# A change to a kernel

A Trainium2 kernel in raw Bass. Each change is traced through the code before it is run; then its result is given, and at the end why.

## The inputs

From the reference program:

~~~python
D_MODEL = 1024
BATCH = 1
SEQ = 256
DEPTH = 1
CONV_WIDTH = 512
CONV_K = 31
HGRN_HEADS = 4
HGRN_DK = 128
HGRN_DV = 128
HGRN_KW = HGRN_HEADS * HGRN_DK
HGRN_VW = HGRN_HEADS * HGRN_DV
CHUNK = 64
MEM_LEN = 256
XA_HEADS = 4
XA_HEAD_DIM = D_MODEL // XA_HEADS
N_GROUPS = 4
EXPERTS_PER_GROUP = 8
N_EXPERTS = N_GROUPS * EXPERTS_PER_GROUP
TOP_K = 2
D_FF = 512
EPS = 1e-6
ROUTER_BIAS_SCALE = 0.01
_COLS = (CONV_WIDTH, CONV_WIDTH, HGRN_KW, HGRN_KW, HGRN_VW, HGRN_VW, D_MODEL, D_MODEL)
IN_COLS = sum(_COLS)
SPLITS = [sum(_COLS[:i]) for i in range(1, len(_COLS))]
DEPTH_2 = 2
GRID_W = 64
CTX_LEN = 256
HEAD_DIM = 64
NA_HEADS = D_MODEL // 2 // HEAD_DIM
NA_WIN_ROWS = 8
NA_WIN_COLS = 16
DIFF_HEAD_DIM = 64
DIFF_V_DIM = 2 * DIFF_HEAD_DIM
DIFF_HEADS = D_MODEL // 2 // DIFF_V_DIM
NA_WIDTH = NA_HEADS * HEAD_DIM
DIFF_QK_WIDTH = DIFF_HEADS * 2 * DIFF_HEAD_DIM
DIFF_V_WIDTH = DIFF_HEADS * DIFF_V_DIM
ATTN_OUT_WIDTH = NA_WIDTH + DIFF_V_WIDTH
CONV_WIDTH_2 = 3
def setup_inputs(seed=0):
    out = dict(first_inputs(seed))
    for name, value in second_inputs(seed + 1).items():
        if name != "x":
            out[name + "_2"] = value
    return out
def setup_inputs(seed=0):
    import zlib
    import numpy as np
    out = dict(_drawn_inputs(seed))
    spreads = {}
    factors = {'norm_mix_g': 2.85,
     'conv_ln_b': 13.709,
     'hgrn_onorm_g': 5.743,
     'norm_xa_g': 8.0,
     'norm_mem_g': 3.864,
     'router_group_b': 64.0,
     'router_expert_b': 21.376,
     'na_rpb_2': 4.899,
     'conv_b': 8.0,
     'conv_ln_g': 8.0,
     'norm_ffn_g': 8.0}
    for name, (base, spread) in spreads.items():
        noise = np.random.default_rng([zlib.crc32(name.encode()), seed]).standard_normal(out[name].shape)
        drawn = base * np.exp(spread * noise) if base else spread * noise
        out[name] = jnp.asarray(drawn.astype(out[name].dtype))
    for name, factor in factors.items():
        out[name] = (out[name] * factor).astype(out[name].dtype)
    return out
~~~

## The kernel

This version passes the check below. Parts that the changes do not touch are left out, as marked.

~~~python
from contextlib import ExitStack
import concourse.bass as bass
from concourse import mybir
F32 = mybir.dt.float32
U32 = mybir.dt.uint32
I32 = mybir.dt.int32
F32R = mybir.dt.float32r
ALU = mybir.AluOpType
ACT = mybir.ActivationFunctionType
AX = mybir.AxisListType
P = 128
T = 256
TT = T // P
D = 1024
KC = D // P
# ... lines 16 to 21 left out
GROUPS, PER_GROUP = 4, 8
EXPERTS = GROUPS * PER_GROUP
FF = 512
PLACES = 64
# ... lines 26 to 28 left out
NMOD = 9
NAH, HD = 8, 64
DH = 4
GRID = 64
# ... lines 33 to 73 left out
def program(nc, x_in, mem, norm_mix_g, w_in, conv_w, conv_b, conv_ln_g, conv_ln_b, conv_w_out, hgrn_lb_logits,
# ... lines 75 to 80 left out
    with ctx:
# ... lines 82 to 85 left out
        with ExitStack() as between:
            x_split, w_split, d_split, h_split = (
                between.enter_context(nc.sbuf_tensor(name, shape, F32R))
                for name, shape in (("x_split", [P, 2, KC, T]), ("w_split", [P, 2, 2, 2, KC, P]), ("d_split", [P, 2, 2, D]),
                                    ("h_split", [P, 2, 2, T])))
        with ExitStack() as between:
            xs, wp, hs = (
                between.enter_context(nc.sbuf_tensor(name, shape, F32R))
                for name, shape in (("xs", [P, KC, 2, T]), ("wp", [P, SLOTS, 2, KC, P]), ("hs", [P, 8, 2, T])))
        ht = sb("ht", [P, KC, KEYS])
        scratch = sb("scratch", [P, SCRATCH])
        ring = sb("ring", [P, RING, UNIT])
        x = sb("x", [P, TT, D])
        side = sb("side", [P, 2, TT * D])
        cx = side[:, 0, :].rearrange("p (t d) -> p t d", t=TT)
        xn = side[:, 1, :].rearrange("p (t d) -> p t d", t=TT)
        gate_b = sb("gate_b", [P, D])
# ... lines 103 to 112 left out
        router_w = sb("router_w", [P, KC, GROUPS + EXPERTS])
        router_b = sb("router_b", [P, GROUPS + EXPERTS])
        comb = sb("comb", [P, TT, EXPERTS])
        mod = sb("mod", [P, 2, NMOD, 2, KC])
        mod_scale = sb("mod_scale", [P, 8, KC])
        silu_c = sb("silu_c", [P, KC, 32])
        small = sb("small", [P, 96])
        lbc = sb("lbc", [P, 2, CC])
        subln = sb("subln", [P, 1])
        zero = sb("zero", [P, 1])
# ... lines 123 to 126 left out
        lo = ctx.enter_context(nc.psum_tensor("lo", [P, 4, 512], F32))
        hi = ctx.enter_context(nc.psum_tensor("hi", [P, 4, 512], F32))
        ident, flip8, rot = mats[:, 0, :], mats[:, 1, :], mats[:, 2, :]
        def part(at, *shape):
            n = 1
            for s in shape:
                n *= s
            v = scratch[:, at:at + n]
            if len(shape) == 1:
                return v
            if len(shape) == 2:
                return v.rearrange("p (a b) -> p a b", a=shape[0])
            return v.rearrange("p (a b c) -> p a b c", a=shape[0], b=shape[1])
# ... lines 140 to 151 left out
        dve_chain, act_chain = sem("dve_chain"), sem("act_chain")
# ... lines 153 to 155 left out
        norm_sq, norm_std, norm_xn = sem("norm_sq"), sem("norm_std"), sem("norm_xn")
# ... lines 157 to 177 left out
        def down_units(f, p):
            return tuple(U_FFN[f] + (5, 11, 15)[p] + j for j in range(2))
# ... lines 180 to 233 left out
        cg_sig, upad, acc = part(0, CC, T), part(1024, CC, 286), part(2168, CC, T)
        qT, kT, cum = part(3192, CC, T), part(4216, CC, T), part(5240, CC, T)
        eb = [part(6264, CC, T), part(0, CC, T)]
        qk = [part(7288, CC, T), part(1024, CC, T)]
        grT = part(8312, CC, T)
        vtok = side[:, 1, 0:TT * CW].rearrange("p (t n) -> p t n", t=TT)
        gcT, grT2 = part(9336, KC, T), part(11384, KC, T)
        ST = ht[:, 0:CC, 0:T].rearrange("p h (t s) -> p h t s", t=TT)
        S01 = ht[:, CC:CC + 2, 0:T].rearrange("p a (b s) -> p a b s", b=2)
        oN = part(4216, CC, T)
# ... lines 244 to 246 left out
        xq, xk, xv = part(4096, KC, T), part(6144, KC, T), part(0, TT, D)
        xp, xpt, xo = part(2048, XH, TT, T), part(12 * D, 2, 2, T), part(4096, KC, T)
        sg, ub, sq = part(12288, 2, T), part(12800, 2, T), part(13312, 2, T)
        rstd_x, rstd_c = part(13824, T), part(14080, T)
        lg = part(4096, TT, GROUPS + EXPERTS)
        hg, onehot, weighted, back = part(0, KC, 2 * PLACES), part(1024, TT, 2, PLACES), part(1280, TT, 2, PLACES), part(1536, T)
        ex_sg, ex_h, ex_hT, ex_y = part(2048, FF), part(2560, FF), part(3072, 4, 2 * PLACES), part(5120, D)
        place, chosen, count = part(4608, TT, EXPERTS + 2), part(4736, TT, EXPERTS), part(4800, TT, EXPERTS)
        before_me, numbers = part(13440, P), part(13440 + P, PLACES)
        dn_w = part(0, 2, UNIT)
        dn_sg, dn_h = (side[:, 1, 4 * T * a:4 * T * a + 4 * T].rearrange("p (f t) -> p f t", f=4) for a in range(2))
        mrow = (part(13440 + P + PLACES, 2 * T), tmp[:])
        fold = desc[:, PER_GROUP:PER_GROUP + 4]
        qe, qo, kaT, va = part(0, CC, T), part(1024, CC, T), part(2048, CC, KEYS), part(4096, 4, CW)
        qbe, qbo, kbT, vb = part(6144, CC, T), part(7168, CC, T), part(8192, CC, KEYS), part(10240, 4, CW)
        ap_, apt = part(12288, 4, KEYS), htpart(3072, 4, T)
        rawq, rawk = part(12288, CC, T), part(13312, CC, T)
        rtmp = htpart(2048, CC, T)
        dO, dsq = part(0, CC, T), part(1024, CC, T)
        bias = side[:, :, :].rearrange("p a (h n) -> p (a h) n", n=T)
        mergeT = htpart(0, KC, T)
# ... lines 268 to 273 stand in the diff
        rope_loaded = sem("rope_loaded")
        lev_diff, lev_exp, lev_qk, lev_s, lev_kept = (sem("lev_" + n) for n in ("diff", "exp", "qk", "s", "kept"))
        rms_sq, rms_ms, rms_std = (sem("rms_" + n) for n in ("sq", "ms", "std"))
        fm_turned, fm_copied, mix_mm, mix_math, cn_act = (sem(n) for n in ("fm_turned", "fm_copied", "mix_mm", "mix_math", "cn_act"))
        xa_q, xa_k, xa_v, xa_v1, xa_s, xa_nm, xa_e, xa_p, xa_t, xa_pt, xa_pv, xa_o = (
            sem("xa_" + n) for n in ("q", "k", "v", "v1", "s", "nm", "e", "p", "t", "pt", "pv", "o"))
        rt_mm, rt_comb, rt_flag, act_in, act_out = (sem(n) for n in ("rt_mm", "rt_comb", "rt_flag", "act_in", "act_out"))
        ex_onehot, ex_weighted, ex_gathered, ex_hg, ex_sgd, ex_hd, ex_turned, ex_hTd, ex_back_turned, ex_back, ex_yd, ex_done = (
            sem("ex_" + n) for n in ("onehot", "weighted", "gathered", "hg", "sg", "h", "turned", "hT", "back_turned", "back", "y", "done"))
        dn_loaded, dn_gu, dn_sgd, dn_hd, dn_down, dn_added = (sem("dn_" + n) for n in ("loaded", "gu", "sg", "h", "down", "added"))
        moe_done = sem("moe_done")
        md_copied, md_turned, md_cols, md_scales = (sem("md_" + n) for n in ("copied", "turned", "cols", "scales"))
        ffn_gu, ffn_dn = sem("ffn_gu"), sem("ffn_dn")
        piece_hi, piece_lo, piece_done = (sem("piece_" + n) for n in ("hi", "lo", "done"))
        g_half, g_sum, g_silu, u_sum, h_mul, h_hi, h_lo = (sem(n) for n in ("g_half", "g_sum", "g_silu", "u_sum", "h_mul", "h_hi", "h_lo"))
        ev_half, ev_done, sq_done, st_done, sd_done, rs_done = (sem(n) for n in ("ev_half", "ev_done", "sq_done", "st_done", "sd_done", "rs_done"))
        un_done, xn_hi, xn_lo = sem("un_done"), sem("xn_hi"), sem("xn_lo")
# ... lines 291 to 299 left out
        def _(sp):
            sp.dma_start(x[:], x_in[0].rearrange("(t p) d -> p t d", p=P)).then_inc(x_loaded, 16)
            def load(n, halves, i=None):
                if i is not None:
                    sp.wait_ge(unit_used[n % RING], i + n // RING)
                elif n >= RING:
                    sp.wait_ge(unit_used[n % RING], n // RING)
                for dst, src in halves():
                    sp.dma_start(dst, src).then_inc(unit_loaded[n % RING], 16)
            def split(v, s, half):
                return (v[:, 0:half], s[:, 0:half]), (v[:, half:2 * half], s[:, half:2 * half])
            def cols_unit(n, w, at, i=None, step=0):
                def halves():
                    cut = slice(at, at + 512) if i is None else bass.ds(i * step + at, 512)
# ... lines 314 to 317 left out
            def mod_units(m):
                for j in range(2):
                    cols_unit(u_mod(m) + j, mod_w_2[m // NMOD], D * (m % NMOD) + 512 * j)
# ... lines 321 to 335 left out
            with sp.Fori(0, EXPERTS // 2) as i:
# ... lines 337 to 340 left out
            sp.wait_ge(rt_flag, 2)
            with sp.If(sp.value_load(overflow[0:1, 0:1], min_val=0, max_val=1)):
                with sp.Fori(0, EXPERTS) as e:
                    sp.wait_ge(dn_added, e + 1)
# ... lines 345 to 348 left out
            def ffn_units(f, l, j):
                wg, wu, wd = ffn_w_gate_2[l, j], ffn_w_up_2[l, j], ffn_w_down_2[l, j]
                def gate_up(n, c, i=None):
                    def halves():
                        v = unit_of(n).rearrange("p (a k n) -> p a k n", a=2, k=KC)
                        cut = bass.ds(c * FCHUNK if i is None else i * (4 * FCHUNK) + c * FCHUNK, FCHUNK)
                        return tuple((v[:, a], w[:, cut].rearrange("(k p) n -> p k n", p=P)) for a, w in ((0, wg), (1, wu)))
                    load(n, halves, i)
                def down(n, c, chunks, i=None):
                    def halves():
                        size = chunks * FCHUNK
                        cut = bass.ds(c * FCHUNK if i is None else i * (4 * FCHUNK) + c * FCHUNK, size)
                        return split(as_rows(n), wd[cut, :].rearrange("(k p) n -> p k n", p=P), chunks)
# ... lines 362 to 386 left out
        def _(pool):
            for dst, src in ((masks, k_masks), (desc[:], k_desc), (scratch[:, 13440:13440 + P + PLACES], k_rank)):
                pool.dma_start(dst, src).then_inc(consts_loaded, 16)
# ... lines 390 to 399 left out
            for dst, src in ((cos, k_rope[:, 0, :]), (sin, k_rope[:, 1, :]), (window, k_window), (lam_in, diff_lambda_2[0].partition_broadcast(P))):
                pool.dma_start(dst, src).then_inc(rope_loaded, 16)
            pool.wait_ge(xn_hi, 4 * KC)
            for t in range(TT):
                for r in range(2):
                    for a in range(T // GRID):
                        src = bass.AP(rpb_pad.tensor, (7 + a - 2 * t - r) * P, [[1, GRID], [15 * P, NAH], [1, GRID]])
                        pool.dma_start(bias[GRID * r:GRID * r + GRID, t::2, GRID * a:GRID * a + GRID], src).then_inc(bias_loaded, 16)
# ... lines 408 to 410 left out
        def _(act):
# ... lines 412 to 414 left out
            def norm_stats(r, src, turned=0, ready=None, squares=xn):
                link(act.activation(small[:, 82:83], eps[:], ACT.Sqrt))
                if turned:
                    act.wait_ge(norm_turned, turned)
                for t in range(TT):
                    if ready:
                        act.wait_ge(ready[0], TT * ready[1] - TT + t + 1)
                    act.activation(squares[:, t, :], src[:, t, :], ACT.Square, accum_out=ss[:, t:t + 1]).then_inc(norm_sq, 1)
                    act.wait_ge(norm_sq, TT * r + t + 1)
                    act.activation(std[:, t:t + 1], ss[:, t:t + 1], ACT.Sqrt, bias=eps[:], scale=1.0 / D).then_inc(norm_std, 1)
            def norm_out(i, off, scale, shift=None):
                for c in range(4, KC):
                    act.wait_ge(norm_turned, 4 * i + c // 2 + 1)
                    act.activation(ht[:, c, off:off + T] if off is not None else merged[:, c, :], hi[:, c // 2, (c % 2) * T:(c % 2 + 1) * T], ACT.Identity,
                                   scale=scale[:, c:c + 1], bias=shift[:, c:c + 1] if shift is not None else 0.0
# ... lines 430 to 445 left out
            norm_stats(0, x, 0)
# ... lines 447 to 454 left out
            def mod_cols(m):
                act.wait_ge(md_turned, m + 1)
                act.activation(mod[:, m // NMOD, m % NMOD].rearrange("p v c -> p (v c)"), hi[:, m % 4, 0:2 * KC], ACT.Copy).then_inc(md_cols, 1)
            for j in range(10):
                if j in (1, 2, 3, 5):
                    src, dst, fun, done = {1: (lo[:, 2:4, :], cg_sig, ACT.Sigmoid, mix_cg), 2: (lo[:, 0:2, :], qT, ACT.Silu, mix_q),
                                           3: (lo[:, 2:4, :], cum, ACT.Sigmoid, mix_f), 5: (lo[:, 2:4, :], grT, ACT.Silu, mix_g)}[j]
                    wait_used(act, u_in(j))
                    act.activation(dst, src, fun).then_inc(done, 1)
                elif j == 4:
                    act.wait_ge(mix_fk, 1)
                    act.activation(eb[0], qk[0], ACT.Ln).then_inc(mix_ln_f, 1)
                elif j >= 6:
# ... lines 468 to 495 left out
            def round_up(n, w, dst, step, it=None):
                wait_unit(act, n, it)
                if it is not None or step > 2:
                    act.wait_ge(ffn_gu, step - 2)
                act.activation(dst, w, ACT.Copy).then_inc(gs_hi, 1)
            def round_down(n, w, b, step, it=None):
                wait_unit(act, n, it)
                if it is not None or step > 2:
                    act.wait_ge(ffn_dn, step - 2)
# ... lines 505 to 514 left out
            norm_stats(1, x, 4, (x_ready, 1))
# ... lines 516 to 521 left out
            norm_stats(2, cx, squares=part(8192, TT, D))
# ... lines 523 to 550 left out
            norm_stats(3, x, 12, (x_ready, 2))
            norm_out(3, 0, col(R_FFN, KC))
            act.wait_ge(fm_turned, 1)
            act.activation(cT, hi[:, :, :], ACT.Copy).then_inc(fm_copied, 1)
            act.wait_ge(fm_copied, 1)
            act.activation(part(8192, KC, T), cT, ACT.Square).then_inc(rms_sq, 1)
            act.wait_ge(rms_ms, 3)
            act.activation(rstd_c, hi[:, 0, 0:T], ACT.Sqrt, bias=eps[:], scale=P / D).then_inc(rms_std, 1)
            act.wait_ge(act_in, 1)
            act.activation(part(4200, TT, GROUPS), part(4192, TT, GROUPS), ACT.Exp).then_inc(act_out, 1)
            act.wait_ge(act_in, 2)
            act.activation(small[:, 34:36], small[:, 32:34], ACT.Exp).then_inc(act_out, 1)
            for h in range(2):
                act.activation(ex_y[:, h * 512:h * 512 + 512], zero[:].broadcast_to([P, 512]), ACT.Copy).then_inc(ex_yd, 1)
            act.activation(back, zero[:].broadcast_to([P, T]), ACT.Copy).then_inc(ex_back, 1)
            with act.Fori(0, EXPERTS // 2) as i:
# ... lines 567 to 577 left out
            act.wait_ge(rt_flag, 2)
            with act.If(act.value_load(overflow[0:1, 0:1], min_val=0, max_val=1)):
                with act.Fori(0, EXPERTS) as e:
# ... lines 581 to 583 left out
            def round_piece(q):
                for n, _, _ in source(q):
                    wait_unit(act, n)
                if q >= SLOTS:
                    act.wait_ge(piece_done, q - SLOTS + 1)
                parts = source(q)
                for n, w, k in parts:
                    act.activation(wp[:, q % SLOTS, 0, k:k + w.shape[1], :], w, ACT.Copy).then_inc(piece_hi, 2 // len(parts))
            def round_next(q):
                if follows(q + SLOTS):
                    round_piece(q + SLOTS)
            def norm_hi(use, c, shift, dst, src):
                act.wait_ge(un_done, KC * use + c + 1)
                act.activation(dst, src, ACT.Identity, bias=shift[:, c:c + 1], scale=1.0).then_inc(xn_hi, 1)
# ... lines 598 to 600 left out
            def up_tile(f, s):
# ... lines 602 to 607 left out
                act.wait_ge(g_sum, n + 1)
# ... lines 609 to 612 left out
            def squares(use, d, e):
# ... lines 614 to 617 left out
                src = cT if use == 0 else xT
                act.activation(sq[:, d % 2], src[:, d], ACT.Square).then_inc(sq_done, 1)
                if d == KC - 2:
                    link(act.activation(small[:, 82:83], eps[:], ACT.Sqrt))
            def deviation(use):
# ... lines 623 to 625 left out
                act.activation(rstd_x if use else rstd_c, lo[:, 3, 0:T], ACT.Sqrt, bias=eps[:], scale=P / D).then_inc(sd_done, 1)
            def downs(f, p, use=None, meanwhile=None):
                for d in range(KC):
# ... lines 629 to 631 left out
                    if use is not None:
                        squares(use, d, E_FFN[f] + KC * p)
# ... lines 634 to 636 left out
                elif use is not None:
# ... lines 638 to 642 left out
                        between(s)
                    if s in EARLY:
                        downs(f, EARLY.index(s))
                downs(f, 2, use, meanwhile)
            def normed(use, shift):
                for c in range(KC):
# ... lines 649 to 659 stand in the diff
                    act.activation(xT, hi[:, :, :], ACT.Copy).then_inc(fm_copied, 1)
                    act.wait_ge(fm_copied, 2)
                    act.wait_ge(xn_lo, KC)
                    act.activation(un, xT, ACT.Square).then_inc(rms_sq, 1)
                elif s == 6:
                    act.wait_ge(rms_ms, 4)
                    act.activation(rstd_x, hi[:, 0, 0:T], ACT.Sqrt, bias=eps[:], scale=P / D).then_inc(rms_std, 1)
            def first_shifted(d):
                act.wait_ge(piece_done, up_q(0, FTILES - 1, 1) + 1)
                norm_hi(1, d, mod[:, 0, 0, 0], xs[:, d, 0], un[:, d])
            ffn(0, 0, first_shifted, residual_columns)
            def context_shifted(d):
                act.wait_ge(piece_done, up_q(1, FTILES - 1, 1) + 1)
                norm_hi(2, d, mod[:, 0, 3, 1], ht[:, d, T:KEYS], un[:, d])
            ffn(1, 1, context_shifted)
            for c in range(KC):
                norm_hi(3, c, mod[:, 0, 3, 0], ht[:, c, 0:T], ht[:, c, 0:T])
# ... lines 677 to 722 left out
            for q in range(Q_ATTO, Q_ATTO + SLOTS):
                round_piece(q)
            for d in range(KC):
                round_next(Q_ATTO + d)
                squares(2, d, E_ATTO)
            deviation(2)
            normed(4, mod[:, 0, 6, 0])
            ffn(2, 3)
            normed(5, mod[:, 1, 0, 0])
            ffn(3, 4)
            normed(6, mod[:, 1, 3, 0])
# ... lines 734 to 754 left out
            for d in range(KC):
                round_next(Q_CMO + d)
                squares(5, d, E_CMO)
            deviation(5)
            normed(7, mod[:, 1, 6, 0])
            def output_squares(d):
                if d:
                    act.wait_ge(fm_turned, 2 + d)
                    for t in range(TT):
                        c = (d - 1) // 2 * P
                        act.activation(cT[:, d - 1, t * P:t * P + P], lo[:, 2 * t + (d - 1) % 2, c:c + P], ACT.Square,
# ... lines 766 to 770 left out
            act.activation(std[:], ss[:], ACT.Sqrt, bias=eps[:], scale=1.0 / D).then_inc(rms_std, 1)
        @block.tensor
        def _(pe):
            def mm(dst, lhsT, rhs, start=True, stop=True, **kw):
                return pe.matmul(dst, lhsT, rhs, start=start, stop=stop, **kw)
            def keep_busy(bank, n):
                for _ in range(n):
                    mm(bank[:, 0:3 * P], ident, mats[:].rearrange("p a n -> p (a n)"), skip_group_check=True)
            def to_features(n, dst, rhs, chunks, last=True):
                for f in range(4):
                    for k in range(chunks):
                        ins = mm(dst(f), as_cols(n)[:, k, f * P:f * P + P], rhs(k), k == 0, k == chunks - 1)
# ... lines 783 to 797 left out
            def normed(i):
                pe.wait_ge(norm_ready, KC * (i + 1))
# ... lines 800 to 809 left out
            normed(0)
# ... lines 811 to 912 left out
            keep_busy(hi[:, 0], 3)
# ... lines 914 to 916 left out
            keep_busy(lo[:, 0], 5)
# ... lines 918 to 930 left out
            def down_step(step, total, j, i, n, buf):
                pe.wait_ge(ds_lo, total)
                for k in range(2):
                    for t in range(TT):
                        for xh, wh in halves:
                            ins = mm(buf(t, j), x_split[:, xh, 2 * i + k, t * P:t * P + P], d_split[:, step % 2, wh, k * 512:k * 512 + 512],
# ... lines 937 to 940 left out
            keep_busy(lo[:, 0], 5)
            norm(1)
            keep_busy(lo[:, 0], 7)
# ... lines 944 to 950 left out
            keep_busy(lo[:, 0], 5)
# ... lines 952 to 991 left out
            keep_busy(lo[:, 0], 5)
            norm(3)
            keep_busy(lo[:, 0], 1)
            normed(3)
            for t in range(TT):
                for k in range(KC):
                    ins = mm(lo[:, 0, t * 64:t * 64 + GROUPS + EXPERTS], ht_tile(k, t), router_w[:, k, :], k == 0, k == KC - 1)
# ... lines 999 to 1005 left out
            keep_busy(hi[:, 1], 4)
            pe.wait_ge(rms_sq, 3)
            for c in range(KC):
                ins = mm(hi[:, 0, 0:T], means[:, 1, :], part(8192, KC, T)[:, c, :], c == 0, c == KC - 1)
            ins.then_inc(rms_ms, 1)
            keep_busy(hi[:, 1], 6)
            pe.wait_ge(rt_comb, 1)
            ranks, counts = lo[:, 1, 0:TT * EXPERTS].rearrange("p (t n) -> p t n", t=TT), lo[:, 1, TT * EXPERTS:(TT + 1) * EXPERTS]
            mm(ranks[:, 0, :], before_me, chosen[:, 0, :])
            mm(ranks[:, 1, :], before_me, chosen[:, 1, :], True, False)
            mm(ranks[:, 1, :], means[:, 0, :], chosen[:, 0, :], False, True)
            for t in range(TT):
                ins = mm(counts, means[:, 0, :], chosen[:, t, :], t == 0, t == 1)
            ins.then_inc(rt_mm, 1)
            pe.wait_ge(rms_std, 3)
            for t in range(TT):
                for h in range(2):
                    ins = mm(hi[:, 2 * t + h, :], zero[:].broadcast_to([P, P]), x[:, 0, 0:512], True, False, skip_group_check=True)
# ... lines 1024 to 1037 left out
            with pe.Fori(0, EXPERTS // 2) as i:
                def places(e, n, bank, lhsT, k, rhs, chunks):
                    ins = mm(lo[PLACES * e:PLACES * e + PLACES, bank, :], lhsT[:, k, PLACES * e:PLACES * e + PLACES], rhs,
                             k == 0, k == chunks - 1, tile_position=(0, PLACES * e))
# ... lines 1042 to 1077 left out
            pe.wait_ge(ex_yd, EXPERTS + 2)
            pe.wait_ge(ex_back, EXPERTS // 2 + 1)
            scatter(True).then_inc(ex_done, 1)
            pe.wait_ge(rt_flag, 2)
            with pe.If(pe.value_load(overflow[0:1, 0:1], min_val=0, max_val=1)):
                with pe.Fori(0, EXPERTS) as e:
# ... lines 1084 to 1089 left out
                        ins.then_inc(dn_gu, 1)
                    w = dn_w[:, 0, :].rearrange("p (k n) -> p k n", k=4)
                    pe.wait_ge(dn_loaded, e * 48 + 48)
                    for f in range(4):
                        pe.wait_ge(dn_hd, e * 4 + (f + 1))
                        for t in range(TT):
# ... lines 1096 to 1101 stand in the diff
                if k < len(freed(q)):
                    ins.then_inc(unit_used[freed(q)[k] % RING], 1)
                ins = mm(dst[:, 0:T], wp[:, q % SLOTS, 1, k, :], rhs[:, k, 0], False, k == n - 1, skip_group_check=True)
                if k == n - 1:
                    ins.then_inc(piece_done, 1)
            def piece(q, dst, n, rhs):
                pe.wait_ge(piece_lo, 2 * q + 2)
                for k in range(n):
                    step(q, dst, k, n, rhs)
            def first_three(q, use):
                if use != 1:
                    keep_busy(lo[:, 0], 5)
                pe.wait_ge(piece_lo, 2 * q + 6)
                for k in range(KC):
# ... lines 1116 to 1129 stand in the diff
                        pe.wait_ge(sd_done, stats + 1)
                    for a in range(2):
                        if s + a > 1:
                            piece(up_q(f, s, a), lo[:, 2 * (s % 2) + a, :], KC, xs)
            def squared(use, d):
                if d == KC - 1:
                    keep_busy(lo[:, 0], 2)
# ... lines 1137 to 1144 left out
            def first_two_downs(f, q, e, n):
                pe.wait_ge(h_lo, FTILES * f + FTILES - 1)
                pe.wait_ge(ev_done, e - 2)
                pe.wait_ge(piece_lo, 2 * q + 4)
                for d in range(2):
                    for k in range(n - 1):
                        step(q + d, hi[:, d, :], k, n, hs)
                pe.wait_ge(h_lo, FTILES * f + FTILES)
                for d in range(2):
                    step(q + d, hi[:, d, :], n - 1, n, hs)
# ... lines 1155 to 1186 left out
            def residual_columns(s):
# ... lines 1188 to 1193 left out
                elif s == 5:
                    pe.wait_ge(rms_sq, 4)
                    for c in range(KC):
                        ins = mm(hi[:, 0, 0:T], means[:, 1, :], un[:, c, :], c == 0, c == KC - 1)
                    ins.then_inc(rms_ms, 1)
                elif s == 8:
# ... lines 1200 to 1202 left out
            keep_busy(lo[:, 0], 8)
# ... lines 1204 to 1230 left out
            keep_busy(hi[:, 0], 9)
# ... lines 1232 to 1258 left out
            for h in range(NAH):
# ... lines 1260 to 1262 left out
                elif h == NAH - 1:
# ... lines 1264 to 1287 left out
            keep_busy(lo[:, 0], 10)
# ... lines 1289 to 1298 left out
            for i in range(3, 3 * KC):
                if i >= 4:
                    pe.wait_ge(cm_out, i - 3)
                piece(Q_CM + i, lo[:, i % 4, :], KC, xs)
# ... lines 1303 to 1309 left out
        def _(dve):
            link = Link(dve, dve_chain)
            tt, ts, stt = dve.tensor_tensor, dve.tensor_scalar, dve.scalar_tensor_tensor
# ... lines 1313 to 1317 left out
            def norm_rows(r, src):
                for t in range(TT):
                    rstd_of(r, t)
                    ts(xn[:, t, :], src[:, t, :], rstd[:, t:t + 1], None, ALU.mult).then_inc(norm_xn, 1)
            def norm(i, r, src, off, scale, shift=None, meanwhile=None):
                norm_rows(r, src)
# ... lines 1324 to 1352 left out
            tt(small[:, 0:CC], col(R_LB, CC), col(R_LB + CC, CC), ALU.subtract).then_inc(cols_ready, 1)
# ... lines 1354 to 1363 left out
            ts(kT, qk[0], -1.0, 1.0, ALU.mult, ALU.add).then_inc(mix_fk, 1)
# ... lines 1365 to 1371 left out
            for c in range(CC):
                ts(acc[:, c, :], upad[:, c, 0:T], col(R2_TAPS + c, 1, 1), col(R_CONVB + c), ALU.mult, ALU.add).then_inc(conv_step, 1)
# ... lines 1374 to 1383 left out
            def diff(v):
                e = eb[v % 2]
                if v <= LEVELS:
                    c, o, half = halves(cum, v), halves(e, v), 1 << (v - 1)
                    edge = c[:, :, 0, half - 1:half].broadcast_to([P, CC * T // (2 * half), half])
                    link(tt(o[:, :, 0, :], edge, c[:, :, 0, :], ALU.subtract))
                    if v < LEVELS:
                        ins = tt(o[:, :, 1, :], c[:, :, 1, :], edge, ALU.subtract)
                    else:
                        ins = dve.tensor_copy(o[:, :, 1, :], c[:, :, 1, :])
                else:
# ... lines 1395 to 1400 left out
                    link(tt(chunk(e, 0), both.broadcast_to([P, CC, CHUNK]), chunk(cum, 0), ALU.subtract))
                    link(tt(chunk(e, 1), last(1).broadcast_to([P, CC, CHUNK]), chunk(cum, 1), ALU.subtract))
                    link(dve.tensor_copy(chunk(e, 2), chunk(cum, 2)))
                    ins = tt(chunk(e, 3), chunk(cum, 3), last(2).broadcast_to([P, CC, CHUNK]), ALU.add)
                ins.then_inc(lev_diff, 1)
                dve.wait_ge(lev_diff, v)
            def keep(v):
                dve.wait_ge(lev_s, v + 1)
                ps = lo[:, 2 * (v % 2):2 * (v % 2) + 2, :].rearrange("p a (b t s) -> p (a b) t s", b=2, t=TT)
                dve.copy_predicated(ST, masks[:, v, :].bitcast(U32).unsqueeze(1).unsqueeze(1).broadcast_to([P, CC, TT, P]), ps).then_inc(lev_kept, 1)
# ... lines 1411 to 1433 left out
            tt(acc, acc, hi[:, 0, 0:T].unsqueeze(1).broadcast_to([P, CC, T]), ALU.subtract).then_inc(mix_math, 1)
# ... lines 1435 to 1437 left out
            tt(acc, acc, eb[1][:, 1, :].unsqueeze(1).broadcast_to([P, CC, T]), ALU.mult).then_inc(mix_math, 1)
# ... lines 1439 to 1441 left out
            stt(oN, oN, col(R_ONORM), grT, ALU.mult, ALU.mult).then_inc(mix_math, 1)
# ... lines 1443 to 1450 left out
            def rest_up(w, dst, hi_half, step):
                dve.wait_ge(gs_hi, step)
                tt(dst, w, hi_half.bitcast(F32), ALU.subtract).then_inc(gs_lo, 1)
            def rest_down(w, b, step):
                dve.wait_ge(ds_hi, step)
                tt(d_split[:, b, 1], w, d_split[:, b, 0].bitcast(F32), ALU.subtract).then_inc(ds_lo, 1)
            def rest_x(rows, use):
                for h in range(2):
                    dve.wait_ge(xs_hi, 2 * use + h + 1)
                    half = slice(4 * h, 4 * h + 4)
                    tt(x_split[:, 1, half], rows[:, half], x_split[:, 0, half].bitcast(F32), ALU.subtract).then_inc(xs_lo, 1)
# ... lines 1462 to 1491 left out
            for l in range(2):
                for v in range(2):
                    m = mod[:, l, :, v, :]
                    ins = tt(m, m, cols[:, 2 + l, 0:NMOD * KC].rearrange("p (m c) -> p m c", c=KC), ALU.add)
                    link(ins)
            for l in range(2):
                for m in (2, 8):
                    link(ts(mod[:, l, m], mod[:, l, m], 0.5, None, ALU.mult))
            uses = [(0, 0, 1, 1), (0, 0, 1, 0), (0, 1, 4, 0), (0, 1, 4, 1), (0, 2, 7, 0), (1, 0, 1, 0), (1, 1, 4, 0), (1, 2, 7, 0)]
            for k, (l, j, m, v) in enumerate(uses):
                ins = stt(mod_scale[:, k, :], mod[:, l, m, v, :], 1.0, col(R_NG2 + (3 * l + j) * KC, KC), ALU.add, ALU.mult)
            ins.then_inc(md_scales, 1)
# ... lines 1504 to 1507 left out
            for h in range(XH):
# ... lines 1509 to 1511 left out
                ts(nm, mx, -XD ** -0.5, None, ALU.mult).then_inc(xa_nm, 1)
# ... lines 1513 to 1515 left out
            for h in range(XH):
# ... lines 1517 to 1519 left out
                for t in range(TT):
                    ts(xp[:, h, t, :], xp[:, h, t, :], r[:, t:t + 1], None, ALU.mult).then_inc(xa_p, 1)
# ... lines 1522 to 1531 left out
            lgs = lo[:, 0, 0:128].rearrange("p (t n) -> p t n", t=TT)[:, :, 0:GROUPS + EXPERTS]
            link(tt(lg, lgs, router_b[:].unsqueeze(1).broadcast_to([P, TT, GROUPS + EXPERTS]), ALU.add))
# ... lines 1534 to 1537 left out
            ghot, shifted, gexp = part(4184, TT, GROUPS), part(4192, TT, GROUPS), part(4200, TT, GROUPS)
            inside, hot1, hot2, rest = (part(4208 + 16 * k, TT, PER_GROUP) for k in range(4))
            both, prod = part(4272, TT, PER_GROUP), part(4288, TT, PER_GROUP * GROUPS)
            def first_best(dst, v, best, n):
                link(tt(dst, v, best.broadcast_to([P, TT, n]), ALU.is_equal))
                link(tt(dst, dst, desc[:, PER_GROUP - n:PER_GROUP].unsqueeze(1).broadcast_to([P, TT, n]), ALU.mult))
                link(dve.tensor_reduce(pick, dst, AX.X, ALU.max))
                link(tt(dst, dst, pick.broadcast_to([P, TT, n]), ALU.is_equal))
            link(dve.tensor_reduce(gmax, groups, AX.X, ALU.max))
            tt(shifted, groups, gmax.broadcast_to([P, TT, GROUPS]), ALU.subtract).then_inc(act_in, 1)
            first_best(ghot, groups, gmax, GROUPS)
            prod4 = prod.rearrange("p t (g j) -> p t g j", g=GROUPS)
            for t in range(TT):
                link(tt(prod4[:, t], experts[:, t], ghot[:, t].unsqueeze(2).broadcast_to([P, GROUPS, PER_GROUP]), ALU.mult))
# ... lines 1552 to 1554 left out
            link(stt(rest, hot1, -3.0e38, inside, ALU.mult, ALU.add))
            link(dve.tensor_reduce(m2, rest, AX.X, ALU.max))
            first_best(hot2, rest, m2, PER_GROUP)
            tt(small[:, 32:34].unsqueeze(2), m2, m1, ALU.subtract).then_inc(act_in, 1)
# ... lines 1559 to 1562 left out
            link(ts(small[:, 36:38], small[:, 34:36], 1.0, None, ALU.add))
# ... lines 1564 to 1567 left out
            link(tt(hot1, hot1, w1.broadcast_to([P, TT, PER_GROUP]), ALU.mult))
            link(tt(hot2, hot2, w2.broadcast_to([P, TT, PER_GROUP]), ALU.mult))
            link(tt(both, hot1, hot2, ALU.add))
            comb4 = comb[:, :, :].rearrange("p t (g j) -> p t g j", g=GROUPS)
            for t in range(TT):
                ins = tt(comb4[:, t], ghot[:, t].unsqueeze(2).broadcast_to([P, GROUPS, PER_GROUP]),
                         both[:, t].unsqueeze(1).broadcast_to([P, GROUPS, PER_GROUP]), ALU.mult)
                if t == 0:
                    link(ins)
            link(ins)
            ts(chosen, comb[:, :, :], 0.0, float(CW), ALU.is_gt, ALU.mult).then_inc(rt_comb, 1)
            link(dve.memset(place, -1.0))
            dve.wait_ge(rt_mm, 2)
            ranks = lo[:, 1, 0:TT * EXPERTS].rearrange("p (t n) -> p t n", t=TT)
# ... lines 1582 to 1588 stand in the diff
            def one_hots(at):
                tt(onehot, numbers4, place[:, :, at].unsqueeze(3).broadcast_to([P, TT, 2, PLACES]), ALU.is_equal).then_inc(ex_onehot, 1)
            def gathered(i=None):
                for j in range(2):
                    dve.wait_ge(ex_gathered, j + 1 if i is None else i * 2 + (j + 3))
                    tt(hg[:, 4 * j:4 * j + 4, :], lo[:, 2 + j, :].rearrange("p (c s) -> p c s", c=4),
                       col(R_FFN + 4 * j, 4).unsqueeze(2).broadcast_to([P, 4, 2 * PLACES]), ALU.mult).then_inc(ex_hg, 1)
            one_hots(slice(0, 2))
# ... lines 1597 to 1602 stand in the diff
                tt(weighted, onehot, comb[:, :, bass.ds(i * 2, 2)].unsqueeze(3).broadcast_to([P, TT, 2, PLACES]), ALU.mult).then_inc(ex_weighted, 1)
                dve.wait_ge(ex_weighted, i + 1)
                one_hots(bass.ds(i * 2 + 2, 2))
                for e in range(2):
                    wait_used(dve, U_MOE + 2 + e, i)
                dve.wait_ge(ex_sgd, i + 1)
                tt(ex_h, ex_sg, lo[:, 1, :], ALU.mult).then_inc(ex_hd, 1)
# ... lines 1610 to 1620 stand in the diff
                        dve.wait_ge(dn_sgd, e * 4 + (f + 1))
                        tt(dn_h[:, f, :], dn_sg[:, f, :], lo[:, f, T:2 * T], ALU.mult).then_inc(dn_hd, 1)
                    dve.wait_ge(dn_down, e + 1)
                    dve.wait_ge(dn_added, e + 1)
                    for t in range(TT):
                        for h in range(2):
                            xr = x[:, t, h * 512:h * 512 + 512]
# ... lines 1628 to 1633 stand in the diff
                parts = source(q)
                for n, w, k in parts:
                    tt(wp[:, q % SLOTS, 1, k:k + w.shape[1], :], w, wp[:, q % SLOTS, 0, k:k + w.shape[1], :].bitcast(F32), ALU.subtract
                       ).then_inc(piece_lo, 2 // len(parts))
            def rest_next(q):
                if follows(q + 3) and (q >= Q_ATTO or q + 3 < Q_ATTO):
# ... lines 1640 to 1648 stand in the diff
                dve.wait_ge(rs_done, use + 1)
            def normed(use, src, scale, shift, rstd_of_all, meanwhile=()):
                for c in range(KC + 1):
                    if c < KC:
                        scaled(un[:, c], src, c, scale, rstd_of_all)
                    if c in meanwhile:
                        rest_piece(meanwhile.index(c))
                    if c:
                        norm_lo(use, c - 1, shift)
            def hidden_lo(f, s):
                dve.wait_ge(h_hi, FTILES * f + s + 1)
                tt(hs[:, s % 8, 1], ub[:, s % 2], hs[:, s % 8, 0].bitcast(F32), ALU.subtract).then_inc(h_lo, 1)
            def both_halves(bank):
                return lo[:, bank, :].rearrange("p (a t) -> p t a", a=2)
            def up_tile(f, s):
                n = FTILES * f + s
                dve.wait_ge(g_half, n + 1)
                tt(sg[:, s % 2], lo[:, 2 * (s % 2), 0:T], sg[:, s % 2], ALU.add).then_inc(g_sum, 1)
# ... lines 1667 to 1676 left out
            def added(q, e, d, dst, g, late):
                dve.wait_ge(piece_done, q + d + 1)
                stt(dst[:, d], hi[:, d % 4, 0:T], g[:, d:d + 1], dst[:, d], ALU.mult, ALU.add).then_inc(ev_half, 1)
# ... lines 1680 to 1682 left out
                stt(dst[:, d], hi[:, d % 4, T:2 * T], g[:, d:d + 1], dst[:, d], ALU.mult, ALU.add).then_inc(ev_done, 1)
                if late:
                    rest_next(q + d)
            def ffn(f, dst, g, meanwhile=None, between=None):
# ... lines 1687 to 1690 left out
                    if s in EARLY:
                        p = EARLY.index(s)
                        for d in range(KC):
                            added(down_q(f, p, 0), E_FFN[f] + KC * p, d, dst, g, False)
                        hidden_lo(f, s)
                for d in range(KC):
# ... lines 1697 to 1704 stand in the diff
            for t in range(TT):
                ins = stt(x[:, t, :], x[:, t, :], rstd[:, t:t + 1], gate_b[:], ALU.mult, ALU.mult).then_inc(xg_ready, 1)
            def first_scaled(s):
                if s == 7:
                    dve.wait_ge(rms_std, 4)
                    link(dve.reciprocal(rstd_x, rstd_x))
                elif 9 <= s <= 16:
                    scaled(un[:, s - 9], xT, s - 9, mod_scale[:, 1], rstd_x)
            ffn(0, cT, mod[:, 0, 2, 1], lambda d: norm_lo(1, d, mod[:, 0, 0, 0]), first_scaled)
            def context_scaled(s):
                if s == 2:
                    inverse(0, rstd_c)
                elif 9 <= s <= 16:
                    scaled(un[:, s - 9], cT, s - 9, mod_scale[:, 3], rstd_c)
            rest_piece(Q_FFN[1] + 3)
            ffn(1, xT, mod[:, 0, 2, 0], None, context_scaled)
            inverse(1, rstd_x)
            for c in range(KC):
                scaled(ht[:, c, 0:T], xT, c, mod_scale[:, 2], rstd_x)
# ... lines 1724 to 1729 left out
            tt(bias, bias, window.unsqueeze(1).broadcast_to([P, 2 * NAH, T]), ALU.add).then_inc(na_bias, 1)
            cosb, sinb = (a.unsqueeze(1).broadcast_to([P, CC, T]) for a in (cos, sin))
# ... lines 1732 to 1746 left out
            link(tt(lam, small[:, 42:43], small[:, 43:44], ALU.subtract))
            link(ts(lam, lam, LAM_INIT, None, ALU.add))
            def na_max(h):
# ... lines 1750 to 1752 left out
                ts(small[:, 48 + b:50 + b], small[:, 56 + b:58 + b], -HD ** -0.5, None, ALU.mult).then_inc(na_nm, 1)
# ... lines 1754 to 1756 left out
            def df_max(h):
                dve.wait_ge(df_s, h + 1)
                link(dve.tensor_reduce(small[:, 56:60], hi[:, :, :], AX.X, ALU.max))
                ts(small[:, 48:52], small[:, 56:60], -HD ** -0.5, None, ALU.mult).then_inc(df_nm, 1)
# ... lines 1761 to 1763 left out
            def na_weights(h):
# ... lines 1765 to 1767 left out
                for t in range(TT):
                    ts(ap_[:, b + t, :], ap_[:, b + t, :], small[:, 76 + b + t:77 + b + t], None, ALU.mult).then_inc(na_p, 1)
# ... lines 1770 to 1781 left out
            for h in range(DH):
# ... lines 1783 to 1785 left out
                link(ts(r[:, 2:4], r[:, 2:4], lam, None, ALU.mult))
                for t in range(TT):
                    link(ts(ap_[:, 2 + t, :], ap_[:, 2 + t, :], r[:, 2 + t:3 + t], None, ALU.mult))
                    stt(ap_[:, t, :], ap_[:, t, :], r[:, t:t + 1], ap_[:, 2 + t, :], ALU.mult, ALU.subtract).then_inc(df_p, 1)
# ... lines 1790 to 1796 left out
            stt(mergeT[:, CC:KC, :], dO, subln[:], dsq, ALU.mult, ALU.mult).then_inc(df_n, 1)
            dve.wait_ge(xs_hi, 7)
            tt(hs[:, 0:CC, 1, :], mergeT[:, 0:CC, :], hs[:, 0:CC, 0, :].bitcast(F32), ALU.subtract).then_inc(xs_lo, 1)
            dve.wait_ge(xs_hi, 8)
            tt(hs[:, CC:KC, 1, :], mergeT[:, CC:KC, :], hs[:, CC:KC, 0, :].bitcast(F32), ALU.subtract).then_inc(xs_lo, 1)
            for q in range(Q_ATTO, Q_ATTO + SLOTS):
                rest_piece(q)
            for d in range(KC):
                added(Q_ATTO, E_ATTO, d, xT, mod[:, 0, 5, 0], True)
            inverse(2, rstd_x)
            normed(2 + 2, xT, mod_scale[:, 4], mod[:, 0, 6, 0], rstd_x)
            rest_piece(Q_FFN[2] + 3)
            ffn(2, xT, mod[:, 0, 8, 0])
            inverse(3, rstd_x)
            normed(5, xT, mod_scale[:, 5], mod[:, 1, 0, 0], rstd_x)
            rest_piece(Q_FFN[3] + 3)
            ffn(3, xT, mod[:, 1, 2, 0])
            inverse(4, rstd_x)
            normed(6, xT, mod_scale[:, 6], mod[:, 1, 3, 0], rstd_x)
            rest_piece(Q_CM + 3)
            def cm_hidden_lo(c):
                dve.wait_ge(xs_hi, 6 + 2 + c + 1)
                tt(hs[:, c, 1], vm[:, c], hs[:, c, 0].bitcast(F32), ALU.subtract).then_inc(xs_lo, 1)
            for c in range(KC):
# ... lines 1821 to 1834 left out
                link(stt(vm[:, c, 1:T], ub[:, c % 2, 0:T - 1], taps[0], vm[:, c, 1:T], ALU.mult, ALU.add))
                link(stt(vm[:, c, 0:T - 1], ub[:, c % 2, 1:T], taps[2], vm[:, c, 0:T - 1], ALU.mult, ALU.add))
# ... lines 1837 to 1842 left out
            for d in range(KC):
                added(Q_CMO, E_CMO, d, xT, mod[:, 1, 5, 0], True)
            inverse(5, rstd_x)
            normed(7, xT, mod_scale[:, 7], mod[:, 1, 6, 0], rstd_x)
            rest_piece(Q_FFN[4] + 3)
            ffn(4, xT, mod[:, 1, 8, 0])
# ... lines 1849 to 1853 left out
            for t in range(TT):
                dst, gain = (v.rearrange("p (j b n) -> p b j n", b=2, n=P) for v in (xn[:, t, :], gate_b[:]))
                for b in range(2):
                    ps = lo[:, 2 * t + b, :].rearrange("p (j n) -> p j n", n=P)
                    stt(dst[:, b], ps, rstd[:, t:t + 1], gain[:, b], ALU.mult, ALU.mult).then_inc(out_ready, 1)
# ... lines 1859 to 1864 left out
def constants():
# ... lines 1866 to 1888 left out
    kc = np.arange(T) % GRID
    window = np.where((kc >= start[:, None]) & (kc < start[:, None] + 16), f(0), f(-1e30)).astype(f)
    desc = np.zeros((P, PER_GROUP + 4), f)
    desc[:, 0:PER_GROUP] = np.arange(PER_GROUP, 0, -1)
    for h in range(2):
        for v in range(2):
            desc[64 * h + v::32, PER_GROUP + 2 * h + v][0:2] = 1.0
# ... lines 1896 to 1902 stand in the diff
    import concourse.bacc as _bacc
    from concourse import mybir as _mybir
    from concourse.bass_utils import run_bass_kernel_spmd as _run
    nc = _bacc.Bacc("TRN2", target_bir_lowering=False, num_devices=1)
    tables = constants()
    rpb = _np.asarray(inputs["na_rpb_2"])[0]
# ... lines 1909 to 1915 left out
    args.append(nc.dram_tensor("out_0_dram", (1, T, D), F32, kind="ExternalOutput").ap())
# ... lines 1917 to 1919 left out
~~~

## The check

Each version is built for the chip and then run in the instruction-level simulator with its race detector on. The run must end, and the outputs must be finite and agree with the reference within bounds. A version can fail by a data race, a semaphore race, a deadlock, NaN or inf, wrong values, a read of memory that it has not written, or a refusal by the build. The simulator fills memory that was never written with NaN and refuses most reads of bytes that still belong to an earlier tile.

## Change 1, to the kernel above

~~~diff
--- before.py
+++ after.py
@@ -268,6 +268,7 @@
         xT = x[:, :, :].rearrange("p t d -> p (t d)").rearrange("p (c t) -> p c t", c=KC)
         cT = side[:, 0, :].rearrange("p (c t) -> p c t", c=KC)
         un = vm = merged
+        u0 = part(8192, KC, T)
         mix_u = sem("mix_u")
         mix_cg, mix_q, mix_f, mix_v, mix_g, mix_gate = (sem("mix_" + n) for n in ("cg", "q", "f", "v", "g", "gate"))
         mix_fk, mix_ln_f, mix_scan, conv_step = (sem(n) for n in ("mix_fk", "mix_ln_f", "mix_scan", "conv_step"))
@@ -649,11 +650,13 @@
                     norm_hi(use, c, shift, xs[:, c, 0], un[:, c])
             act.wait_ge(md_scales, 1)
             act.wait_ge(x_ready, TT * 3)
-            for q in range(3):
-                round_piece(q)
-            normed(0, mod[:, 0, 0, 1])
+            for c in range(KC):
+                norm_hi(0, c, mod[:, 0, 0, 1], xs[:, c, 0], u0[:, c])
+                if c < 3:
+                    round_piece(c)
             round_piece(3)
-            norm_stats(4, x, squares=part(8192, TT, D))
+            act.wait_ge(moe_done, 1)
+            norm_stats(4, x, squares=part(6144, TT, D))
             def residual_columns(s):
                 if s == 3:
                     act.wait_ge(fm_turned, 2)
@@ -1096,6 +1099,12 @@
                             for h in range(2):
                                 ins = mm(hi[:, 2 * t + h, :], dn_h[:, f, t * P:t * P + P], w[:, f, h * 512:h * 512 + 512], f == 0, f == 3)
                     ins.then_inc(dn_down, 1)
+                pe.wait_ge(dn_added, EXPERTS + 1)
+                for t in range(TT):
+                    for h in range(2):
+                        ins = mm(hi[:, 2 * t + h, :], zero[:].broadcast_to([P, P]), x[:, 0, 0:512])
+                ins.then_inc(dn_down, 1)
+            keep_busy(lo[:, 0], 7)
             pe.wait_ge(x_ready, TT * 3)
             def step(q, dst, k, n, rhs):
                 ins = mm(dst, wp[:, q % SLOTS, 0, k, :], rhs[:, k].rearrange("p a t -> p (a t)"), k == 0, False, skip_group_check=True)
@@ -1116,14 +1125,26 @@
                     pe.wait_ge(xn_lo, KC * use + k + 1)
                     for j in range(3):
                         step(q + j, lo[:, j, :], k, KC, xs)
+            def first_staggered():
+                order = ((0, 0), (0, 1), (1, 0), (1, 1), (0, 2), (1, 2), (2, 0), (2, 1), (2, 2)) + tuple((j, k) for k in range(3, KC) for j in range(3))
+                chunks = pieces = 0
+                for j, k in order:
+                    if j == pieces:
+                        pieces += 1
+                        pe.wait_ge(piece_lo, 2 * pieces)
+                    if k == chunks:
+                        chunks += 1
+                        pe.wait_ge(xn_lo, chunks)
+                    step(j, lo[:, j, :], k, KC, xs)
             def up_tile(f, s, use, stats):
                 n = FTILES * f + s
                 if n >= 2:
                     pe.wait_ge(g_sum, n - 1)
                     pe.wait_ge(u_sum, n - 1)
-                if s == 0:
-                    if n >= 2:
-                        pe.wait_ge(g_sum, n)
+                if f == 0 and s == 0:
+                    first_staggered()
+                elif s == 0:
+                    pe.wait_ge(g_sum, n)
                     first_three(up_q(f, 0, 0), use)
                 else:
                     if s == 1 and stats is not None:
@@ -1582,7 +1603,7 @@
             link(stt(count, ranks, 1.0, chosen, ALU.add, ALU.mult))
             link(ts(place[:, :, 0:EXPERTS], count, 1.0 / CW, -1.0, ALU.mult, ALU.add))
             link(dve.tensor_reduce(small[:, 80:81], lo[:, 1, TT * EXPERTS:(TT + 1) * EXPERTS], AX.X, ALU.max))
-            ts(small[:, 81:82], small[:, 80:81], 20.0, None, ALU.is_gt).then_inc(rt_flag, 1)
+            ts(small[:, 81:82], small[:, 80:81], float(PLACES), None, ALU.is_gt).then_inc(rt_flag, 1)
             dve.wait_ge(rt_flag, 1)
             dve.tensor_copy(overflow[:], small[:, 81:82]).then_inc(rt_flag, 1)
             numbers4 = numbers.unsqueeze(1).unsqueeze(1).broadcast_to([P, TT, 2, PLACES])
@@ -1597,6 +1618,9 @@
             gathered()
             dve.wait_ge(rms_std, 3)
             link(dve.reciprocal(rstd_c, rstd_c))
+            dve.wait_ge(md_scales, 1)
+            for c in range(KC):
+                stt(u0[:, c], cT[:, c], mod_scale[:, 0, c:c + 1], rstd_c, ALU.mult, ALU.mult).then_inc(un_done, 1)
             with dve.Fori(0, EXPERTS // 2) as i:
                 dve.wait_ge(ex_onehot, i + 1)
                 dve.wait_ge(ex_back_turned, i + 1)
@@ -1610,11 +1634,10 @@
                 gathered(i)
             dve.wait_ge(ex_done, 1)
             x2 = x[:, :, :].rearrange("p t (h n) -> p (t h) n", h=2)
-            tt(x2, x2, hi[:, :, :], ALU.add).then_inc(moe_done, 1)
-            dve.wait_ge(moe_done, 1)
             with dve.If(dve.value_load(overflow[0:1, 0:1], min_val=0, max_val=1)):
-                ts(chosen, place[:, :, 0:EXPERTS], 20.0, None, ALU.is_ge).then_inc(rt_flag, 1)
-                dve.wait_ge(rt_flag, 3)
+                tt(x2, x2, hi[:, :, :], ALU.add).then_inc(rt_flag, 1)
+                ts(chosen, place[:, :, 0:EXPERTS], float(PLACES), None, ALU.is_ge).then_inc(rt_flag, 1)
+                dve.wait_ge(rt_flag, 4)
                 tt(comb[:, :, :], comb[:, :, :], chosen, ALU.mult).then_inc(dn_added, 1)
                 with dve.Fori(0, EXPERTS) as e:
                     for f in range(4):
@@ -1628,6 +1651,7 @@
                             ins = stt(xr, hi[:, 2 * t + h, :], comb[:, t, bass.ds(e, 1)], xr, ALU.mult, ALU.add)
                     ins.then_inc(dn_added, 1)
                 dve.wait_ge(dn_added, EXPERTS + 1)
+                dve.wait_ge(dn_down, EXPERTS + 1)
             tt(small[:, 83:84], eps[:], eps[:], ALU.add).then_inc(x_ready, TT)
             def rest_piece(q):
                 dve.wait_ge(piece_hi, 2 * q + 2)
@@ -1640,9 +1664,9 @@
                     rest_piece(q + 3)
             def scaled(dst, src, c, scale, rstd_of_all):
                 stt(dst, src[:, c], scale[:, c:c + 1], rstd_of_all, ALU.mult, ALU.mult).then_inc(un_done, 1)
-            def norm_lo(use, c, shift):
+            def norm_lo(use, c, shift, src=un):
                 dve.wait_ge(xn_hi, KC * use + c + 1)
-                stt(xs[:, c, 1], un[:, c], shift[:, c:c + 1], xs[:, c, 0].bitcast(F32), ALU.add, ALU.subtract).then_inc(xn_lo, 1)
+                stt(xs[:, c, 1], src[:, c], shift[:, c:c + 1], xs[:, c, 0].bitcast(F32), ALU.add, ALU.subtract).then_inc(xn_lo, 1)
             def inverse(use, dst):
                 dve.wait_ge(sd_done, use + 1)
                 dve.reciprocal(dst, dst).then_inc(rs_done, 1)
@@ -1697,8 +1721,13 @@
                     added(down_q(f, 2, 0), E_FFN[f] + 2 * KC, d, dst, g, True)
                     if meanwhile:
                         meanwhile(d)
-            normed(0, cT, mod_scale[:, 0], mod[:, 0, 0, 1], rstd_c, (1, 3, 5))
+            for c in range(KC):
+                norm_lo(0, c, mod[:, 0, 0, 1], u0)
+                if c < 3:
+                    rest_piece(c)
+            tt(x2, x2, hi[:, :, :], ALU.add).then_inc(moe_done, 1)
             rest_piece(Q_FFN[0] + 3)
+            dve.wait_ge(moe_done, 1)
             dve.wait_ge(gain_loaded, 16)
             dve.wait_ge(norm_std, TT * 5)
             link(dve.reciprocal(rstd[:], std[:]))
@@ -1896,7 +1925,6 @@
     rank = np.zeros((P, P + PLACES), f)
     rank[:, 0:P] = (s < t) / f(CW)
     rank[:, P:] = np.arange(PLACES)
-    rank[:, P + 20:] = -7
     return {"k_mats": mats, "k_masks": masks, "k_rope": rope, "k_window": window, "k_desc": desc, "k_rank": rank}
 def kernel(**inputs):
     import numpy as _np
~~~

### Trace

1. Diff in order.
 - `u0 = part(8192, KC, T)` names scratch columns 8192 to 10239.
 - ACT: norm_hi(0, c) reads u0 and is interleaved with round_piece(0..2). A wait on moe_done 1 is added, and the squares of norm_stats(4) move to 6144..8191.
 - PE: a zeroing of `hi` at the end of the overflow branch (dn_down +1), then keep_busy on lo bank 0.
 - PE: first_staggered replaces first_three for f=0, s=0.
 - DVE: the overflow threshold goes from 20 to 64.
 - DVE: u0 is written before the expert loop, with un_done +1 each.
 - DVE: the x2 add leaves its old place. One copy goes into the branch (rt_flag), another after x_ready (moe_done).
 - DVE: a wait on dn_down 33; norm_lo takes `src`; the first norm_lo calls read u0.
 - Constants: the -7 fill of `numbers` from 20 on is removed.

2. Are the u0 bytes free when DVE writes them? ACT wrote squares of cT to part(8192), and PE read them into hi bank 0 with rms_ms. ACT waits `rms_ms, 3`, then increments rms_std, and DVE waits `rms_std, 3`. So PE's read is finished. The DVE reciprocal of rstd_c goes through link, the same-engine chain. mod_scale is covered by the md_scales wait. cT was complete before its squares, hence before rms_std.

3. Does anything overwrite u0 before its last read? Expert buffers: hg 0..1023, onehot to 1279, weighted to 1535, back to 1791, ex_sg from 2048, ex_hT to 3583, place and count below 5120, ex_y 5120..6143. The new squares end at 8191. Nothing printed meets 8192..10239.

4. Squares at 6144..8191: in the overflow branch these could be the second half of dn_w. ACT waits moe_done 1, which DVE raises after the branch, where it waited dn_down 33; PE had finished its dn_w reads. Without overflow, the older cross-attention reads precede ex_done on PE, and DVE waits ex_done. Where `cos` and `sin` live is in left-out lines.

5. un_done and xn_hi counts: the u0 loop gives 8 increments, as the removed normed(0) did. norm_hi(0, c) waits c+1, so use 1 still starts at 9. norm_lo(0, c) waits xn_hi c+1 and still increments xn_lo 8 times.

6. Deadlock between ACT and DVE? ACT runs norm_hi 0, piece 0, norm_hi 1, piece 1, norm_hi 2, piece 2, norm_hi 3..7, piece 3, then waits moe_done. DVE runs norm_lo 0, rest 0 (piece_hi 2), norm_lo 1, rest 1 (4), norm_lo 2, rest 2 (6), the other chunks, then the add with moe_done, then rest 3 (piece_hi 8). ACT's piece 3 comes ahead of its moe_done wait, and DVE's moe_done comes ahead of its piece_hi 8 wait. norm_std 10 follows moe_done on ACT. No cycle appears.

7. first_staggered by hand:
 - (0,0): piece_lo 2, xn_lo 1. (0,1): xn_lo 2. (1,0): piece_lo 4. (1,1): none.
 - (0,2): xn_lo 3. (1,2): none. (2,0): piece_lo 6. (2,1) and (2,2): none.
 - (0,3): xn_lo 4, and so on until (0,7) takes xn_lo 8; the last is (2,7).

 Each piece meets k = 0..7 once, in order, in its own lo bank, so start at k=0 clears only that bank. piece_done rises for pieces 0, 1, 2 in order. PE can begin piece 0 before rest 1, so could `freed(0)` release a unit too early? `piece` waits only 2*q+2 before calling the same step, so the freeing scheme already has to be sound at that level. Using j as q needs up_q(0, 0, 0) = 0; the old round_piece(0..2), with `Q_FFN[0] + 3` beside a literal round_piece(3), gives this.

8. The dropped guard for f=0 had n=0 and never acted; for f>0, n is at least 2, so the unconditional wait is the old one.

9. Can PE overwrite hi before the late x2 add? x_ready now fires ahead of that add. PE's first pieces go to lo banks 0, 1 and 2; the keep_busy calls next to the x_ready wait and in first_three use lo bank 0. From n=2 PE waits `g_sum, n - 1`, and DVE issues g_sum inside ffn, after the add. residual_columns first acts on hi at a later tile (ACT's partner is s == 3). So PE's hi writes for the FFN follow the add, and no bank conflict arises.

10. Does anything read x too early after x_ready? ACT's norm_stats has its own moe_done wait. The xg_ready scaling follows DVE's moe_done wait and norm_std 10. PE's turning of x is in left-out lines; by tile 3 it is behind g_sum 2 anyway, and the scaled x is signalled by xg_ready. Whether those lines wait on it is not shown.

11. Overflow branch: the add of hi gives rt_flag 3, chosen gives 4, and DVE waits 4, closing the read-after-write on x and chosen. The other engines wait only for 2. comb gives dn_added 1, and 32 experts bring 33. PE waits 33, so the last hi reads are over, writes zero times x into all four banks and raises dn_down to 33. DVE waits 33. The final add therefore adds zero, so the expert sum is not counted twice. x is finite, and its read ends before DVE writes it. The operand `zero` broadcast to 128 by 128 matches the earlier zeroing matmul.

12. Without overflow, hi holds the scatter result after ex_done, and x2 is added exactly once. The add has one PSUM and one SBUF tensor input, which VectorE allows.

13. keep_busy(lo[:, 0], 7): the last readers of lo bank 0 in the expert loop feed ex_hT, ahead of ex_yd 34, on which PE waited. In the branch the reads of lo[:, f] precede dn_hd, also waited on. Bank 0 is then restarted with k=0.

14. Capacity: ranks are 0-based and place is -1 for tokens not chosen. With numbers 0..63, ranks 0..63 are one-hot served. Overflow is count > 64, and the fallback takes place >= 64. The two sets partition the tokens, as 20 did with the fill at -7. `place` has 34 columns, so the slice at i*2+2 = 32 for i=15 fits.

15. Other waiters on moe_done might exist in left-out pool or SP lines. A later moe_done delays them; gain_loaded is awaited only after moe_done, so that path does not close a loop.

16. Weighing: no fault follows from the printed lines. The riskiest new access is DVE's read of `hi[:, :, :]` after x_ready has released PE; `pe.wait_ge(g_sum, n - 1)` closes it, and ACT's early reach for x is closed by `act.wait_ge(moe_done, 1)`. The change is forecast to pass. The remaining doubt lies in the unseen residual and pool lines.

Verdict before the run: it passes the check (chance of passing: 85 in 100).

### Result

The version failed with a data race.

~~~text
RaceCondition: Single-core race (core 0)
WRITE(scratch) without proper synchronization with prior op READ(wp) which is DVE instruction #464, but this WRITE is only synchronized with DVE instructions through #463.
Prior Instruction I-14238 : DVE TensorTensor out=[dt.float32r@wp_set+7168:[[8192, 128], [1, 1024]]] in=[dt.float32@ring_set+18560:[[24576, 128], [256, 8], [1, 128]], dt.float32@wp_set+6144:[[8192, 128], [1, 1024]]] op=AluOpType.subtract  update:S[piece_lo]+=2
Current Instruction I-1103 : ACT Activation wait:S[act_chain]>=6 out=[dt.float32@scratch_set+6144:[[14336, 128], [1, 1024]], dt.float32@ss_set:[[2, 128], [1, 1]]] in=[dt.float32@x_set:[[2048, 128], [1, 1024]], 0, 1, 0] func=ActivationFunctionType.Square  update:S[norm_sq]++1
~~~

## Trying a fix

The message pairs ACT's squares, written at scratch 6144, with DVE #464, `rest_piece(3)`, reading wp 6144 and writing wp 7168. Each `with ExitStack() as between:` frees its tensors, so xs, wp, hs likely share bytes with ht and scratch: xs (4096 columns) with ht (4096), wp (8192) with scratch 0..8191, hs with 8192..12287. Slot 3 of wp is thus 6144..8191, the whole new square buffer. `moe_done` covers DVE only through #463, the add; rest 3 follows it, and the squares would also destroy piece 3. The changed line `squares=part(6144, TT, D)` set this off. Squares need bytes outside live wp. Columns 8192..10239 serve: the last u0 read, `norm_lo(0, 7)`, precedes `moe_done`, while delaying the squares past rest 3 would still ruin wp.

~~~diff
--- before.py
+++ after.py
@@ -657,5 +657,5 @@
             round_piece(3)
             act.wait_ge(moe_done, 1)
-            norm_stats(4, x, squares=part(6144, TT, D))
+            norm_stats(4, x, squares=part(8192, TT, D))
             def residual_columns(s):
                 if s == 3:
~~~

ACT's squares now land on u0 and the start of hs. All u0 reads come before the add that raises `moe_done`, and ACT waits for it. The first hs writes belong to ffn 0, after DVE's wait on `norm_std` 10, and the older version used the same columns. No count changes. Left-out waiters on `moe_done` or readers of x could hide a second fault, but that risk looks small. Chance of passing: 88 in 100.

The patched version passed the check.

The pass bears out that the 6144 buffer was the fault. Moving the squares to `part(8192, TT, D)` cures it: they leave wp, and the added moe_done wait now also orders them after the last read of u0. It gives up only the separate buffer for the squares. The message itself shows that wp and scratch share bytes, and the printed order puts the add straight before `rest_piece(3)`. The exact place of hs over scratch is inferred from the sizes, and that no left-out line uses u0 or hs in between rests on unprinted lines. The patched version was not run on a chip.

## Why change 1 failed

The deciding rule comes from the code and the message: where two engines access the same bytes and at least one writes, the accesses need an order between them, whatever the tensors are called, and a write must also not replace data that is still to be read. Before the change the squares lay at `part(8192, TT, D)`, outside wp, so slot 3 needed no wait against them. By the code a chip would be harmed too: squares of x replace rounded weights, and the Trainium skill's architecture overview calls unsynced concurrent access to the same memory a real hazard.

The trace in hindsight. Step 4 went wrong. It tested `squares=part(6144, TT, D)` against `dn_w` and the older attention buffers, and assumed that only names made by `part(...)` share scratch. Step 6 had already set down the fatal order, ACT's piece 3 before its moe_done wait and DVE's rest 3 after moe_done, but used it only to exclude a deadlock.

Step 3's "Nothing printed meets 8192..10239" is false as well: `hs` slots 0..3 most likely lie there. That overlap is harmless by the printed order: ACT's hidden tile waits `act.wait_ge(g_sum, n + 1)`, and DVE issues g_sum inside `ffn`, after the last `norm_lo(0, ...)` read of `u0`. The patched version puts the squares on those same columns, which is safe because moe_done follows those reads.

Step 16 ranked the read of `hi` as the riskiest access and missed this write. Its "no fault follows from the printed lines" is false too: the two `ExitStack` blocks and the order of the calls are printed. The trace named no fault at all.

To carry over. When a change moves a scratch buffer, map its new columns against every tensor that can hold the same bytes, those allocated in a scope closed before scratch was declared included. For each overlap, check that the accesses are ordered and that no data still to be read is overwritten.
